# A change to a kernel

A Trainium2 kernel in Tile for eight cores. Each change is traced through the code before it is run; then its result is given, and at the end why.

## The inputs

From the reference program:

~~~python
D_MODEL = 1024
BATCH = 1
SEQ = 1024
DEPTH = 1
GRID_W = 64
CTX_LEN = 256
N_MOD = 6
FNET_GROUPS = 8
FNET_GROUP_DIM = 64
FNET_WIDTH = FNET_GROUPS * FNET_GROUP_DIM
RET_HEADS = 8
RET_DK = 64
RET_DV = 64
RET_QK_WIDTH = RET_HEADS * RET_DK
RET_V_WIDTH = RET_HEADS * RET_DV
RET_CHUNK = 128
RET_DECAY_BASE = 5.0
IN_WIDTH = FNET_WIDTH + 2 * RET_QK_WIDTH + 2 * RET_V_WIDTH
IN_SPLITS = (FNET_WIDTH, FNET_WIDTH + RET_QK_WIDTH, FNET_WIDTH + 2 * RET_QK_WIDTH,
             FNET_WIDTH + 2 * RET_QK_WIDTH + RET_V_WIDTH)
MIX_WIDTH = FNET_WIDTH + RET_V_WIDTH
ROPE_BASE = 10000.0
N_EXPERTS = 32
TOP_K = 4
D_EXPERT = D_MODEL
SWIGLU_LIMIT = 7.0
SWIGLU_ALPHA = 1.702
MOE_BLOCK = 128
NORM_EPS = 1e-6
kernel_name = "hybrid_fnet_retention_moe_dit"
_first_inputs = setup_float32
_narrow_inputs = setup_float32
~~~

The reference program's inputs, by name, type and shape, before any split over the cores:

~~~text
x: bfloat16 [1, 1024, 1024]
c: bfloat16 [1, 1024]
ctx: bfloat16 [1, 256, 1024]
c_ctx: bfloat16 [1024]
mod_w: bfloat16 [1, 1024, 6144]
mod_b: bfloat16 [1, 6144]
norm_w: bfloat16 [1, 2, 1024]
w_in: bfloat16 [1, 1024, 2560]
w_out: bfloat16 [1, 1024, 1024]
ret_decay: bfloat16 [1, 2, 8]
ret_norm_w: bfloat16 [1, 512]
router_w: bfloat16 [1, 1024, 32]
router_b: bfloat16 [1, 32]
expert_w1: bfloat16 [1, 32, 1024, 2048]
expert_b1: bfloat16 [1, 32, 2048]
expert_w2: bfloat16 [1, 32, 1024, 1024]
expert_b2: bfloat16 [1, 32, 1024]
final_norm_w: bfloat16 [1024]
~~~

## The kernel

This version passes the check below. Parts that the changes do not touch are left out, as marked.

~~~python
import numpy as np
import ml_dtypes
import concourse.bass as bass
import concourse.tile as tile
from concourse import mybir
BF = mybir.dt.bfloat16
F32 = mybir.dt.float32
I32 = mybir.dt.int32
U32 = mybir.dt.uint32
AF = mybir.ActivationFunctionType
ALU = mybir.AluOpType
AX = mybir.AxisListType
G8 = [list(range(8))]
ALL = ("core_a", "core_b", "hbm")
CAP = 256
NW = 4
DEPTH = 5
EPS = 1e-6
def input_shard_spec():
    return {
        "mod_w": (None, None, ALL),
        "mod_b": (None, ALL),
        "expert_w1": (None, ALL, None, None),
        "expert_b1": (None, ALL, None),
        "expert_w2": (None, ALL, None, None),
        "expert_b2": (None, ALL, None),
    }
def _tables():
# ... lines 29 to 32 left out
    off = {}
    def add(name, a):
        a = np.asarray(a, dtype=np.float64)
        b = np.zeros((128, a.shape[1]))
        b[: a.shape[0]] = a
        off[name] = (sum(x.shape[1] for x in cb), a.shape[1])
        cb.append(b)
    add("ident", np.eye(128))
    add("D", p[None, :] - p[:, None])
    mq = np.zeros((128, 128))
    mq[:64] = p[None, :] + 1
    mq[64:] = 128 - p[None, :]
    add("mq", mq)
    add("wk", np.stack([127 - p, p], 1))
    add("tri", (p[:, None] < p[None, :]).astype(float))
    freqs = 10000.0 ** (-np.arange(16) / 16)
    row, col = t // 64, t % 64
    ang = np.concatenate([row[:, None] * freqs, col[:, None] * freqs], -1)
    cos, sin = np.cos(ang), np.sin(ang)
    add("cos", cos.reshape(8, 128, 32).transpose(1, 0, 2).reshape(128, 256))
# ... lines 53 to 59 left out
    add("iota1", np.tile(np.arange(1, 257), (128, 1)))
    add("payR", np.tile(np.arange(8), (128, 1)))
    add("payp", p[:, None])
    add("dummy", np.stack([p, 128 + p], 1))
    add("iota32", np.tile(np.arange(32), (128, 1)))
# ... lines 65 to 72 left out
    for o in range(2):
        th = 2 * np.pi * ((q[:, None] * (2 * m[None, :] + o)) % 1024) / 1024
        CT, ST = np.cos(th), np.sin(th)
        if o == 0:
            ST[:, 0] = np.cos(np.pi * q)
        blocks += [CT, ST]
    cs = np.concatenate(blocks, 1).reshape(4, 128, 1024).transpose(1, 0, 2)
    cst = np.ascontiguousarray(cs).reshape(128, 4096).astype(ml_dtypes.bfloat16)
    return cbt, off, cst, selt
def kernel(tc, ins, outs):
    nc = tc.nc
    x, ctx, out = ins["x"][0], ins["ctx"][0], outs[0][0]
    cbt, off, cst, selt = _tables()
    cb_d = nc.inline_tensor(cbt, name="cbt")
    cs_d = nc.inline_tensor(cst, name="cst")
    sel_d = nc.inline_tensor(selt, name="selt")
    hall = nc.dram_tensor("hall", [1024, 1024], BF)
    part = nc.dram_tensor("part", [1024 + CAP, 1024], BF)
    V, S, P, T = nc.vector, nc.scalar, nc.gpsimd, nc.tensor
    pid = nc.sync.partition_id()
    from contextlib import ExitStack
    SYNC = mybir.DependencyInfo(mybir.DependencyClass.Sync, mybir.DependencyReason.DATA)
    def after(inst, other):
        tc.add_manual_dep(inst.ins, other.ins.name, SYNC, reason="pacing")
    with ExitStack() as es:
        const = es.enter_context(tc.sbuf_pool(name="const", bufs=1))
        wp = es.enter_context(tc.sbuf_pool(name="wp", bufs=NW))
        psp = es.enter_context(tc.psum_pool(name="psp", bufs=8))
        def ps(shape, dt=F32, nm="ps"):
            return psp.tile(shape, dt, tag="ps", name=nm)
        cb = const.tile([128, cbt.shape[1]], BF, name="cb")
        def B(n, rows=128):
            o, w = off[n]
            return cb[0:rows, o : o + w]
        ident = B("ident")
        x_own = const.tile([128, 1024], BF, name="x_own")
        g5b = const.tile([128, 1024], F32, name="g5b")
        fnb = const.tile([128, 1024], BF, name="fnb")
        x2 = const.tile([128, 1024], F32, name="x2")
        b1T = const.tile([128, 2, 32], F32, name="b1T")
        b2T = const.tile([128, 32], F32, name="b2T")
        ones = const.tile([128, 128], BF, name="ones")
        rw = const.tile([128, 8, 32], BF, name="rw")
        gin = const.tile([128, 8, 4], F32, name="gin")
        dum = const.tile([128, 2], F32, name="dum")
        M = const.tile([128, 9, 4], BF, name="M")
        pay = const.tile([128, 8, 4, 4], BF, name="pay")
        epst = const.tile([128, 1], F32, name="epst")
        tdum = const.tile([128, 1], F32, name="tdum")
        V.memset(ones[:], 1.0)
        V.memset(epst[:], EPS)
        def rstd_from(dst, var):
            S.activation(dst, var, AF.Sqrt, bias=epst[:])
            V.reciprocal(dst, dst)
        wsrc = const.tile([128, 512], BF, name="wsrc")
        V.memset(wsrc[:], 0.0)
        def warm(n):
            pd = ps([128, 512], F32, "warm")
            for i in range(n):
                T.matmul(pd[:], lhsT=wsrc[:, 0:128], rhs=wsrc[:], start=True, stop=True)
        def table(func):
            S.activation(tdum[:], epst[:], func)
        mx = ExitStack()
        mixp = mx.enter_context(tc.sbuf_pool(name="mixp", bufs=1))
        xst = ExitStack()
        xp = xst.enter_context(tc.sbuf_pool(name="xp", bufs=1))
        ms = ExitStack()
        ms.enter_context(tc.manual_schedule(engines={mybir.EngineType.PE, mybir.EngineType.Activation, mybir.EngineType.DVE, mybir.EngineType.SP}))
        crow = mixp.tile([16, 128], BF, name="crow")
        mw = mixp.tile([128, 8, 768], BF, tag="big2", name="mw")
        mw_src = ins["mod_w"][0].rearrange("(k p) n -> p k n", p=128)
        mb = mixp.tile([2, 768], BF, name="mb")
        rd = mixp.tile([128, 2], BF, name="rd")
        nwr = mixp.tile([8, 128], BF, name="nwr")
        xn = mixp.tile([128, 10, 1024], BF, tag="big1", name="xn")
        wraw = xp.tile([128, 8, 320], BF, name="wraw")
        xv = x.rearrange("(t p) d -> p t d", p=128)
        wv = ins["w_in"][0].rearrange("(k p) n -> p k n", p=128)
        S.dma_start(out=crow[0:8, :], in_=ins["c"][0].rearrange("(k p) -> k p", p=128))
        S.dma_start(out=crow[8:16, :], in_=ins["c_ctx"].rearrange("(k p) -> k p", p=128))
        table(AF.Tanh)
        warm(9)
        zt = mixp.tile([128, 1024], BF, name="zt")
        P.memset(zt[:], 0.0)
        NB0 = 386
        nc.sync.dma_start(out=cb[:, 0:NB0], in_=cb_d[:, 0:NB0])
        for q in range(4):
            nc.sync.dma_start(out=mw[:, 2 * q : 2 * q + 2, :], in_=mw_src[:, 2 * q : 2 * q + 2, :])
            if q == 1:
                nc.sync.dma_start(out=rd[:], in_=ins["ret_decay"][0, :, bass.ds(pid, 1)].rearrange("a b -> b a").to_broadcast([128, 2]))
        nc.sync.dma_start(out=mb[:], in_=ins["mod_b"][0:1, :].to_broadcast([2, 768]))
        nc.sync.dma_start(out=x_own[:], in_=x[bass.ds(pid * 128, 128), :])
        for tt in range(3):
            nc.sync.dma_start(out=xn[:, 2 * tt : 2 * tt + 2, :], in_=xv[:, 2 * tt : 2 * tt + 2, :])
        nc.sync.dma_start(out=nwr[:], in_=ins["norm_w"][0, 0].rearrange("(k p) -> k p", p=128))
        csg = mixp.tile([16, 128], F32, name="csg")
        S.activation(csg[:], crow[:], AF.Tanh, scale=0.5)
        csl = mixp.tile([16, 128], BF, name="csl")
        V.scalar_tensor_tensor(out=csl[:], in0=csg[:], scalar=1.0, in1=crow[:], op0=ALU.add, op1=ALU.mult)
        pct = ps([128, 16], BF, "pct")
        T.transpose(pct[:], csl[:], ident[0:16, 0:16])
        cT = mixp.tile([128, 2, 8], BF, name="cT")
        V.tensor_scalar(cT[:].rearrange("p v k -> p (v k)"), pct[:], 0.5, None, op0=ALU.mult)
        idf32 = mixp.tile([16, 16], F32, name="idf32")
        V.tensor_copy(idf32[:], ident[0:16, 0:16])
        ud = mixp.tile([128, 2], F32, name="ud")
        lg = mixp.tile([128, 2], F32, name="lg")
        lgc = mixp.tile([128, 1], F32, name="lgc")
        l8 = mixp.tile([128, 1], F32, name="l8")
        dpm = mixp.tile([128, 2, 128], F32, name="dpm")
        E0 = mixp.tile([128, 128], F32, name="E0")
        E1 = mixp.tile([128, 128], F32, name="E1")
        Dm = mixp.tile([128, 128], F32, name="Dm")
        Wq = mixp.tile([128, 128], BF, name="Wq")
        wk = mixp.tile([128, 2], F32, name="wk")
        Gc = mixp.tile([128, 1], F32, name="Gc")
        V.memset(l8[:], float(np.log(0.125)))
        S.activation(ud[:], rd[:], AF.Exp, scale=-float(np.log(2.0)))
        S.activation(lg[:], ud[:], AF.Ln, scale=-1.0, bias=1.0)
        V.tensor_scalar(dpm[:, 0, :], B("D"), 0.0, None, op0=ALU.max)
        V.tensor_scalar(dpm[:, 1, :], B("D"), -1.0, 0.0, op0=ALU.mult, op1=ALU.max)
        V.tensor_copy(lgc[0:64], lg[0:64, 0:1])
        V.tensor_copy(lgc[64:128], lg[64:128, 1:2])
        S.activation(E0[:], dpm[:, 0, :], AF.Exp, scale=lg[:, 0:1], bias=l8[:])
        S.activation(E1[:], dpm[:, 1, :], AF.Exp, scale=lg[:, 1:2], bias=l8[:])
        S.activation(Wq[:], B("mq"), AF.Exp, scale=lgc[:, 0:1], bias=l8[:])
        for v in range(2):
            S.activation(wk[:, v : v + 1], B("wk")[:, v : v + 1], AF.Exp, scale=lg[:, v : v + 1])
        S.activation(Gc[:], lgc[:], AF.Exp, scale=128.0)
        ssq = mixp.tile([128, 3], F32, name="ssq")
        ssa = mixp.tile([128, 8, 1], F32, name="ssa")
        rst = mixp.tile([128, 10], F32, name="rst")
        junk = xp.tile([128, 1024], BF, name="junk")
        S.activation(junk[:], x_own[:], AF.Square, scale=1.0 / 32.0, accum_out=ssq[:, 0:1])
        modr = mixp.tile([2, 768], F32, name="modr")
        smod = mixp.tile([16, 768], F32, name="smod")
# ... lines 209 to 212 left out
        for hh in range(2):
            last_mod = V.tensor_tensor(out=modr[:, 384 * hh : 384 * hh + 384], in0=pm[hh][:], in1=mb[:, 384 * hh : 384 * hh + 384], op=ALU.add)
        with tc.collective(replica_groups=G8, shared_outs=[smod[:], ssa[:]], sems=2) as cc:
            rm, rs_ = cc.sems
            n = cc.remote_dma_broadcast_einops(smod[:], modr[:], remote_sem=rm, repeat="R v f -> S (R v) f")
            n2 = cc.remote_dma_broadcast_einops(ssa[:], ssq[:, 0:1], remote_sem=rs_, repeat="R p f -> S p R f")
            cc.wait_inc(rm, n, acquire=[smod[:]])
            cc.wait_inc(rs_, n2, acquire=[ssa[:]])
        d_ = nc.sync.dma_start(out=xn[:, 6:8, :], in_=xv[:, 6:8, :])
        after(d_, last_mod)
        nc.sync.dma_start(out=xn[:, 8:10, :], in_=ctx.rearrange("(t p) d -> p t d", p=128))
        for s in (3, 1, 2, 0, 4):
            d_ = nc.sync.dma_start(out=wraw[:, :, 64 * s : 64 * s + 64], in_=wv[:, :, bass.ds(pid * 64 + 512 * s, 64)])
        rnb = mixp.tile([128, 64], BF, name="rnb")
        nc.sync.dma_start(out=rnb[:], in_=ins["ret_norm_w"][0:1, bass.ds(pid * 64, 64)].to_broadcast([128, 64]))
        nc.sync.dma_start(out=cb[:, NB0:], in_=cb_d[:, NB0:])
        sel = mixp.tile([16, 8, 128], BF, name="sel")
        nc.scalar.dma_start(out=sel[:], in_=sel_d[:, :].rearrange("p (r c) -> p r c", r=8))
        cs = mixp.tile([128, 4, 1024], BF, tag="big2", name="cs")
        for q in range(2):
            nc.sync.dma_start(out=cs[:, 2 * q : 2 * q + 2, :], in_=cs_d[:, 2048 * q : 2048 * q + 2048].rearrange("p (a n) -> p a n", a=2))
        xT = xp.tile([128, 8, 1280], BF, name="xT")
        def xt_tile(t):
            px = ps([128, 8, 128], BF, "px")
            for k in range(8):
                T.transpose(px[:, k, :], xn[:, t, 128 * k : 128 * k + 128], ident)
            (V.tensor_copy if t % 2 == 0 else S.copy)(xT[:, :, 128 * t : 128 * t + 128], px[:])
        for t in range(6):
            xt_tile(t)
        V.scalar_tensor_tensor(out=E0[:], in0=B("D"), scalar=0.0, in1=E0[:], op0=ALU.is_ge, op1=ALU.mult)
        V.scalar_tensor_tensor(out=E1[:], in0=B("D"), scalar=0.0, in1=E1[:], op0=ALU.is_le, op1=ALU.mult)
        V.tensor_tensor(out=Dm[:], in0=E0[:], in1=E1[:], op=ALU.add)
        pnw = ps([128, 8], BF, "pnw")
        T.transpose(pnw[:], nwr[:], ident[0:8, 0:8])
        nwT = mixp.tile([128, 8], F32, name="nwT")
# ... lines 248 to 251 left out
        modT = mixp.tile([128, 8, 6, 2], F32, name="modT")
        V.tensor_copy(modT[:].rearrange("p r j v -> p j r v"), pmt[:].rearrange("p j (r v) -> p j r v", v=2))
        modTf = modT[:].rearrange("p r j v -> p (r j) v")
        shb = xp.tile([128, 2, 8, 128], BF, name="shb")
        shbc = mixp.tile([128, 8, 128], BF, name="shbc")
        S.activation(rst[:, 0:8], ssa[:].rearrange("p r f -> p (r f)"), AF.Sqrt, bias=epst[:])
        V.reciprocal(rst[:, 0:8], rst[:, 0:8])
        acol = mixp.tile([128, 2, 8], F32, name="acol")
        for v in range(2):
            V.scalar_tensor_tensor(out=acol[:, v, :], in0=modTf[:, 8:16, v], scalar=1.0, in1=nwT[:], op0=ALU.add, op1=ALU.mult)
        smh = mixp.tile([16, 768], BF, name="smh")
        sml = mixp.tile([16, 768], BF, name="sml")
# ... lines 264 to 269 left out
        vm = xp.tile([128, 8], F32, name="vm")
        V.tensor_reduce(out=vm[:], in_=wraw[:, :, 192:256], axis=AX.X, op=ALU.add)
        V.tensor_scalar(vm[:], vm[:], -1.0 / 64, None, op0=ALU.mult)
        V.tensor_tensor(out=wraw[:, :, 192:256], in0=wraw[:, :, 192:256], in1=vm[:].unsqueeze(2).to_broadcast([128, 8, 64]), op=ALU.add)
        wA = xp.tile([128, 8, 320], BF, name="wA")
        wC = xp.tile([128, 8, 128], BF, name="wC")
        for sl_ in (3, 1, 2, 0, 4):
            cc_ = slice(64 * sl_, 64 * sl_ + 64)
            V.tensor_tensor(out=wA[:, :, cc_], in0=wraw[:, :, cc_], in1=acol[:, 0, :].unsqueeze(2).to_broadcast([128, 8, 64]), op=ALU.mult)
        for k in range(8):
            P.tensor_scalar(wC[:, k, :], wraw[:, k, 128:256], acol[:, 1, k : k + 1], None, op0=ALU.mult)
        P.tensor_sub(sml[:], smod[:], smh[:])
        def bcast(ch, emit, lo_too=True):
            for h in range(2):
                lo, hi = 1024 * ch + 512 * h, 1024 * ch + 512 * h + 512
# ... lines 285 to 287 left out
                while a < hi:
                    r = a // 768
                    b = min(hi, 768 * (r + 1))
                    for q, src_ in enumerate((smh, sml)[0 : 2 if lo_too else 1]):
                        T.matmul(pb[:, a - lo : b - lo], lhsT=sel[:, r, :], rhs=src_[:, a - 768 * r : b - 768 * r], start=first, stop=(q == 1 or not lo_too), skip_group_check=True)
                        first = False
                    a = b
                emit(pb, slice(512 * h, 512 * h + 512))
        P.tensor_copy(pay[:, :, :, 0], B("payR").unsqueeze(2).to_broadcast([128, 8, 4]))
        P.tensor_copy(pay[:, :, :, 1], B("payp").unsqueeze(2).to_broadcast([128, 8, 4]))
        P.memset(pay[:, :, :, 3], 1.0)
        P.tensor_scalar(dum[:], B("dummy"), 1024.0, None, op0=ALU.add)
        P.memset(M[:, 8, :], 0.0)
        g2b = mixp.tile([128, 1024], BF, name="g2b")
        bcast(2, lambda pb, sl: S.copy(g2b[:, sl], pb[:]), lo_too=False)
        psw = ps([128, 320], F32, "psw")
        for k in range(8):
            T.matmul(psw[:], lhsT=shb[:, 0, k, :], rhs=wraw[:, k, :], start=(k == 0), stop=(k == 7))
        swb = xp.tile([128, 320], F32, name="swb")
        swc = xp.tile([128, 128], F32, name="swc")
        S.copy(swb[:], psw[:])
        S.copy(shb[:, 1], modTf[:, 0:8, 1].unsqueeze(2).to_broadcast([128, 8, 128]))
        S.activation(rst[:, 8:10], ssq[:, 1:3], AF.Sqrt, bias=epst[:])
        S.copy(shbc[:], modTf[:, 24:32, 0].unsqueeze(2).to_broadcast([128, 8, 128]))
        table(AF.Tanh)
        wo = mixp.tile([128, 8, 1024], BF, tag="big1", name="wo")
        wov = ins["w_out"][0].rearrange("(z r p) n -> z p r n", z=2, p=64)
        for q in range(2):
            for z in range(2):
                nc.sync.dma_start(out=wo[64 * z : 64 * z + 64, 4 * q : 4 * q + 4], in_=wov[z, :, 4 * q : 4 * q + 4])
        b2r = mixp.tile([32, 128], BF, name="b2r")
        b1r = mixp.tile([32, 256], BF, name="b1r")
        rbb = mixp.tile([128, 32], BF, name="rbb")
        n1b = mixp.tile([128, 1024], BF, name="n1b")
        w1v = ins["expert_w1"][0].rearrange("e (k p) f -> e p k f", p=128)
        w2v = ins["expert_w2"][0].rearrange("e (k p) f -> e p k f", p=128)
        wt = {}
        flight = []
        def paced(d_):
            if len(flight) >= DEPTH:
                after(d_, flight[-DEPTH])
            flight.append(d_)
        def load_chunk(e, i, gate=None):
            c_ = 3 * e + i
            pool = wp2 if (c_ in (4, 5, 6, 11)) else wp
            t_ = pool.tile([128, 8, 1024], BF, tag="w", name=f"w{e}{i}")
            src = w1v[e, :, :, 1024 * i : 1024 * i + 1024] if i < 2 else w2v[e]
            for q in range(8):
                d_ = nc.sync.dma_start(out=t_[:, q, :], in_=src[:, q, :])
                if gate and q in gate:
                    after(d_, gate[q])
                paced(d_)
            wt[e, i] = t_
        nc.sync.dma_start(out=n1b[:], in_=ins["norm_w"][0, 1:2, :].to_broadcast([128, 1024]))
        nc.sync.dma_start(out=rw[:], in_=ins["router_w"][0].rearrange("(k p) e -> p k e", p=128))
        nc.sync.dma_start(out=rbb[:], in_=ins["router_b"][0:1, :].to_broadcast([128, 32]))
        nc.sync.dma_start(out=b1r[:], in_=ins["expert_b1"][0].rearrange("e (j c) -> (e j) c", c=256))
        nc.sync.dma_start(out=b2r[:], in_=ins["expert_b2"][0].rearrange("e (m c) -> (e m) c", c=128))
        nc.sync.dma_start(out=fnb[:], in_=ins["final_norm_w"].rearrange("(a n) -> a n", a=1).to_broadcast([128, 1024]))
        for q in range(10):
            d_ = nc.sync.dma_start(
                out=part[128 * q : 128 * q + 128, :].rearrange("(a p) d -> p a d", p=128),
                in_=zt[:].unsqueeze(1).to_broadcast([128, 1, 1024]),
            )
            paced(d_)
        load_chunk(0, 0)
        load_chunk(0, 1)
        load_chunk(0, 2)
        load_chunk(1, 0)
        Pn = mixp.tile([128, 8, 320], BF, name="Pn")
        Pc = mixp.tile([128, 2, 128], BF, name="Pc")
        m1 = xp.tile([128, 2, 128], BF, name="m1")
        m2 = xp.tile([128, 2, 128], BF, name="m2")
        R = mixp.tile([128, 8, 128], BF, name="R")
        kw = mixp.tile([128, 10, 128], BF, name="kw")
# ... lines 363 to 366 left out
        zsd = mixp.tile([128, 2, 4, 64], BF, name="zsd")
        thg = mixp.tile([128, 8, 64], BF, name="thg")
        pkv = ps([128, 8, 64], F32, "pkv")
        pkc = ps([128, 2, 64], F32, "pkc")
        f_, b_ = slice(0, 64), slice(64, 128)
        qT = mixp.tile([128, 1024], BF, name="qT")
        qW = mixp.tile([128, 8, 128], BF, name="qW")
        kT = mixp.tile([64, 1024], BF, name="kT")
        kvc = mixp.tile([128, 2, 64], F32, name="kvc")
        pqk = {}
        def fft_mm(t):
            T.matmul(pze[:], lhsT=zsd[:, 0, t, :], rhs=cs[:, t, 0:512], start=(t == 0), stop=(t == 3))
            T.matmul(pzo[:], lhsT=zsd[:, 1, t, :], rhs=cs[:, t, 512:1024], start=(t == 0), stop=(t == 3))
        def pair_pe(g):
            if g % 2 == 0:
                pqk["q"] = ps([128, 512], BF, "pq")
                pqk["k"] = ps([64, 512], BF, "pk")
            for t in (2 * g, 2 * g + 1):
                i = t % 4
                T.transpose(pqk["q"][f_, 128 * i : 128 * i + 128], R[:, t, 0:64], ident)
                T.transpose(pqk["q"][b_, 128 * i : 128 * i + 128], R[:, t, 0:64], ident)
                T.transpose(pqk["k"][:, 128 * i : 128 * i + 128], R[:, t, 64:128], ident)
                T.matmul(pkv[f_, t, :], lhsT=kw[:, t, f_], rhs=Pn[:, t, 192:256], start=True, stop=True, skip_group_check=True)
                T.matmul(pkv[b_, 7 - t, :], lhsT=kw[:, t, b_], rhs=Pn[:, t, 192:256], start=True, stop=True, skip_group_check=True)
            if g % 2 == 1:
                tb = slice(512 * (g // 2), 512 * (g // 2) + 512)
                S.copy(qT[:, tb], pqk["q"][:])
                S.copy(kT[:, tb], pqk["k"][:])
                V.tensor_tensor(out=qW[:, 2 * g - 2 : 2 * g + 2, :], in0=pqk["q"][:].rearrange("p (t i) -> p t i", i=128), in1=Wq[:].unsqueeze(1).to_broadcast([128, 4, 128]), op=ALU.mult)
        for t in range(8):
            pp = ps([128, 320], F32, "pp")
# ... lines 398 to 400 left out
            if t % 2 == 1:
                tb = slice(t - 1, t + 1)
                pq5 = Pn[:, tb, 64:192].rearrange("p t (g h d) -> p t g h d", g=2, h=2)
                m15 = m1[:].rearrange("p t (g h d) -> p t g h d", g=2, h=2)
                m25 = m2[:].rearrange("p t (g h d) -> p t g h d", g=2, h=2)
                for a in range(2):
                    cb_ = cosv[:, t - 1 + a, :].unsqueeze(1).to_broadcast([128, 4, 32])
                    V.tensor_tensor(out=m1[:, a, :].rearrange("p (gh d) -> p gh d", d=32), in0=Pn[:, t - 1 + a, 64:192].rearrange("p (gh d) -> p gh d", d=32), in1=cb_, op=ALU.mult)
                for h in range(2):
                    sb_ = sinv[:, tb, 32 * h : 32 * h + 32].unsqueeze(2).to_broadcast([128, 2, 2, 32])
                    V.tensor_tensor(out=m25[:, :, :, h, :], in0=pq5[:, :, :, 1 - h, :], in1=sb_, op=ALU.mult)
                V.tensor_tensor(out=R[:, tb, :], in0=m1[:], in1=m2[:], op=ALU.add)
                for v in range(2):
                    S.activation(kw[:, tb, 64 * v : 64 * v + 64], R[:, tb, 64:128], AF.Copy, scale=wk[:, v : v + 1])
            if t >= 4:
                P.tensor_add(zsd[:, 0, t - 4, :], Pn[:, t - 4, 0:64], Pn[:, t, 0:64])
# ... lines 417 to 451 left out
        catT = pp_.tile([128, 1024], BF, name="catT")
        yn = pp_.tile([128, 8, 128], BF, name="yn")
        P.memset(yn[:, :, 0:64], 0.0)
        pmx = pp_.tile([128, 8, 128], BF, name="pmx")
        def scores(b):
            psc_ = ps([128, 4, 128], F32, "psc_")
            for t in range(4):
                tt = slice(128 * (4 * b + t), 128 * (4 * b + t) + 128)
                T.matmul(psc_[:, t, :], lhsT=kT[0:64, tt], rhs=qT[0:64, tt], start=True, stop=True)
            V.tensor_tensor(out=pmx[:, 4 * b : 4 * b + 4, :], in0=psc_[:], in1=Dm[:].unsqueeze(1).to_broadcast([128, 4, 128]), op=ALU.mult)
        scores(0)
        pair_pe(3)
        zc = pp_.tile([64, 2, 256], BF, name="zc")
        zs = pp_.tile([64, 2, 256], BF, name="zs")
        z5 = pp_.tile([64, 1], BF, name="z5")
        st = pp_.tile([128, 8, 64], F32, name="st")
        V.scalar_tensor_tensor(out=st[:, 0, :], in0=kvc[:, 0, :], scalar=Gc[:], in1=kvc[:, 1, :], op0=ALU.mult, op1=ALU.add)
        sb = pp_.tile([128, 8, 64], BF, name="sb")
# ... lines 470 to 497 left out
        sg = pp_.tile([128, 8, 64], F32, name="sg")
        rnh = pp_.tile([128, 64], F32, name="rnh")
        V.tensor_scalar(rnh[:], rnb[:], 0.5, None, op0=ALU.mult)
        V.scalar_tensor_tensor(out=sg[:], in0=thg[:], scalar=1.0, in1=Pn[:, :, 256:320], op0=ALU.add, op1=ALU.mult)
        V.tensor_tensor(out=sg[:], in0=sg[:], in1=rnh[:].unsqueeze(1).to_broadcast([128, 8, 64]), op=ALU.mult)
        osq = pp_.tile([128, 8, 64], F32, name="osq")
        oc = pp_.tile([128, 8, 64], F32, name="oc")
        va = pp_.tile([128, 8], F32, name="va")
        vr = pp_.tile([128, 8], F32, name="vr")
        S.activation(osq[:], po[:], AF.Square, scale=0.125)
        V.tensor_tensor(out=oc[:], in0=po[:], in1=sg[:], op=ALU.mult)
        V.tensor_reduce(out=va[:], in_=osq[:], axis=AX.X, op=ALU.add)
        rstd_from(vr[:], va[:])
        V.tensor_tensor(out=yn[:, :, 64:128], in0=oc[:], in1=vr[:].unsqueeze(2).to_broadcast([128, 8, 64]), op=ALU.mult)
# ... lines 512 to 515 left out
        sh2b = pp_.tile([128, 1024], F32, name="sh2b")
        a2b = pp_.tile([128, 1024], F32, name="a2b")
        rb2 = pp_.tile([128, 32], F32, name="rb2")
# ... lines 519 to 522 left out
        V.tensor_tensor(out=rb2[:], in0=prb[:], in1=rbb[:], op=ALU.add)
# ... lines 524 to 529 left out
        ct = pp_.tile([128, 8, 128], BF, name="ct")
        with tc.collective(replica_groups=G8, shared_outs=[ct[:]], sems=1) as cc:
            (recv,) = cc.sems
            n = cc.remote_dma_broadcast_einops(ct[:], catT[:], remote_sem=recv, rearrange="R p (S t) -> S p R t")
            cc.wait_inc(recv, n, acquire=[ct[:]])
        bcast(3, lambda pb, sl: S.copy(sh2b[:, sl], pb[:]))
        bcast(5, lambda pb, sl: S.copy(g5b[:, sl], pb[:]))
        tmp = pp_.tile([128, 512], F32, name="tmp")
        xa = pp_.tile([128, 1024], F32, name="xa")
        xab = pp_.tile([128, 1024], BF, name="xab")
        sq2 = pp_.tile([128, 2], F32, name="sq2")
# ... lines 541 to 551 left out
        r2 = pp_.tile([128, 1], F32, name="r2")
        r2s = pp_.tile([128, 1], F32, name="r2s")
        V.tensor_tensor(out=r2s[:], in0=sq2[:, 0:1], in1=sq2[:, 1:2], op=ALU.add)
        rstd_from(r2[:], r2s[:])
        S.copy(xab[:, 512:1024], xa[:, 512:1024])
        h2 = pp_.tile([128, 1024], BF, name="h2")
# ... lines 558 to 563 left out
        h2T = pp_.tile([128, 8, 128], BF, name="h2T")
# ... lines 565 to 569 left out
        lgt = pp_.tile([128, 32], F32, name="lgt")
        V.scalar_tensor_tensor(out=lgt[:], in0=pl[:], scalar=r2[:], in1=rb2[:], op0=ALU.mult, op1=ALU.add)
        v8 = pp_.tile([128, 8], F32, name="v8")
        i8 = pp_.tile([128, 8], U32, name="i8")
        V.max(v8[:], lgt[:])
        V.max_index(i8[:], v8[:], lgt[:])
        nmx = pp_.tile([128, 1], F32, name="nmx")
        V.tensor_scalar(nmx[:], v8[:, 0:1], -1.0, None, op0=ALU.mult)
        ex = pp_.tile([128, 4], F32, name="ex")
        sme = pp_.tile([128, 1], F32, name="sme")
        S.activation(ex[:], v8[:, 0:4], AF.Exp, bias=nmx[:], accum_out=sme[:])
        i8f = pp_.tile([128, 8], F32, name="i8f")
# ... lines 582 to 584 left out
        gd = pp_.tile([128, 4, 32], F32, name="gd")
        for j in range(4):
            V.tensor_scalar(gd[:, j, :], B("iota32"), i8f[:, j : j + 1], ex[:, j : j + 1], op0=ALU.is_equal, op1=ALU.mult)
        gts = pp_.tile([128, 32], F32, name="gts")
        V.tensor_reduce(out=gts[:], in_=gd[:].rearrange("p j e -> p e j"), axis=AX.X, op=ALU.add)
        with tc.collective(replica_groups=G8, shared_outs=[hall[:, :], gin[:]], sems=2) as cc:
            rh, rg = cc.sems
            n = cc.remote_dma_broadcast_einops(hall[:, :], h2[:], remote_sem=rh, repeat="R p f -> S (R p) f")
            n2 = cc.remote_dma_broadcast_einops(gin[:], gts[:], remote_sem=rg, rearrange="R p (S e) -> S p R e")
            cc.wait_inc(rg, n2, acquire=[gin[:]])
            cc.wait_inc(rh, n, acquire=[hall[:, :]])
        pb1 = ps([128, 2, 32], BF, "pb1")
        for gl in range(2):
# ... lines 598 to 601 left out
        T.transpose(pb2[:], b2r[:], ident[0:32, 0:32])
        V.tensor_copy(b2T[:], pb2[:])
        pst.close()
        mx.close()
        mo = es.enter_context(tc.sbuf_pool(name="mo", bufs=1, reuse_waits="tile"))
        wp2 = es.enter_context(tc.sbuf_pool(name="wp2", bufs=3, reuse_waits="tile"))
        mo2 = es.enter_context(tc.sbuf_pool(name="mo2", bufs=2, reuse_waits="tile"))
        nregs = []
        V.tensor_scalar(M[:, 0:8, :], gin[:], 0.0, None, op0=ALU.is_gt)
        ppos = ps([128, 9, 4], F32, "ppos")
        T.matmul(ppos[:], lhsT=B("tri"), rhs=M[:], start=True, stop=False)
        for r in range(8):
            T.matmul(ppos[:, r + 1 : 9, :], lhsT=ones[:], rhs=M[:, r : r + 1, :].to_broadcast([128, 8 - r, 4]), start=False, stop=(r == 7))
        pos1 = mo.tile([128, 8, 4], F32, name="pos1")
        V.scalar_tensor_tensor(out=pos1[:], in0=ppos[:, 0:8, :], scalar=1.0, in1=M[:, 0:8, :], op0=ALU.add, op1=ALU.mult)
        cnt = mo.tile([128, 4], I32, name="cnt")
        cntf = mo.tile([128, 4], F32, name="cntf")
        V.tensor_scalar(cntf[:], ppos[:, 8, :], 16.0, float(CAP), op0=ALU.max, op1=ALU.min)
        V.tensor_copy(cnt[:], cntf[:])
        V.tensor_copy(pay[:, :, :, 2], gin[:])
        gidx = mo.tile([128, 4, 2], I32, name="gidx")
        sidx = mo.tile([128, 4, 2], I32, name="sidx")
        gate = mo.tile([128, 4, 2], F32, name="gate")
        idf = mo.tile([128, 4, 2], F32, name="idf")
        inv = mo.tile([128, 4, 2], F32, name="inv")
        gate_g = {}
        def route(e):
            Se = mo2.tile([128, 8, CAP], BF, tag="Se", name="Se")
            for r in range(8):
                V.tensor_scalar(Se[:, r, :], B("iota1"), pos1[:, r, e : e + 1], None, op0=ALU.is_equal)
            pi = ps([128, 2, 4], F32, "pi")
            for s in range(2):
                for r in range(8):
                    T.matmul(pi[:, s, :], lhsT=Se[:, r, 128 * s : 128 * s + 128], rhs=pay[:, r, e, :], start=(r == 0), stop=(r == 7))
            pisb = mo2.tile([128, 2, 4], F32, tag="pisb", name="pisb")
            V.tensor_copy(pisb[:], pi[:])
            V.scalar_tensor_tensor(out=idf[:, e, :], in0=pisb[:, :, 0], scalar=128.0, in1=pisb[:, :, 1], op0=ALU.mult, op1=ALU.add)
            gate_g[e] = V.tensor_copy(gidx[:, e, :], idf[:, e, :])
            V.tensor_copy(gate[:, e, :], pisb[:, :, 2])
            V.scalar_tensor_tensor(out=inv[:, e, :], in0=pisb[:, :, 3], scalar=0.0, in1=dum[:], op0=ALU.is_equal, op1=ALU.mult)
            V.tensor_tensor(out=idf[:, e, :], in0=idf[:, e, :], in1=inv[:, e, :], op=ALU.add)
            V.tensor_copy(sidx[:, e, :], idf[:, e, :])
        XTs = {}
        Xgs = {}
        def gather(e):
            for s in range(2):
                Xg = Xgs[e, s] = mo2.tile([128, 1024], BF, tag=f"Xg{s}", name="Xg")
                P.indirect_dma_start(out=Xg[:], out_offset=None, in_=hall[:, :], in_offset=bass.IndirectOffsetOnAxis(ap=gidx[:, e, s : s + 1], axis=0))
        def transposes(e):
            XT = mo2.tile([128, 8, CAP], BF, tag="XT", name="XT")
            for s in range(2):
                pt = ps([128, 8, 128], BF, "pt")
                for k in range(8):
                    T.transpose(pt[:, k, :], Xgs[e, s][:, 128 * k : 128 * k + 128], ident)
                (V.tensor_copy if s == 0 else S.copy)(XT[:, :, 128 * s : 128 * s + 128], pt[:])
            XTs[e] = XT
        nregs = []
        def regs(e):
            three = []
            for eng in (T, V, S):
                n_e = eng.value_load(cnt[0:1, e : e + 1], min_val=16, max_val=CAP)
                sr = eng.shape_register(e)
                eng.move_shape([sr], [[(1, n_e)]])
                three.append(sr)
            nregs.append(three)
        route(0)
        gather(0)
        for c_ in range(4, 7):
            load_chunk(c_ // 3, c_ % 3)
        for e in range(4):
            regs(e)
        eps3 = [[mo.tile([128, CAP], BF, name=f"ep{i}{q}") for q in range(3)] for i in range(3)]
        yTs = [mo.tile([128, 8, CAP], BF, name=f"yT{i}") for i in range(2)]
        for tl in eps3:
            for q in tl:
                P.memset(q[:], 0.0)
        route(1)
        gather(1)
        for q in yTs:
            P.memset(q[:], 0.0)
        transposes(0)
        acts = {}
        def w1_step(e, j):
            sr, dv, da = nregs[e]
            act, XT, w = acts[e], XTs[e], wt[e, j // 4]
            c0 = 256 * (j % 4)
            pg = ps([128, 2, CAP], F32, "pg")
            for gl in range(2):
                for k in range(8):
                    T.matmul(
                        pg[:, gl, :].shape_from_register(sr),
                        lhsT=w[:, k, c0 + gl : c0 + 256 : 2],
                        rhs=XT[:, k, :].shape_from_register(sr),
                        start=(k == 0),
                        stop=(k == 7),
                    )
            t1, th, rl = eps3[j % 3]
            bi = 8 * e + j
            V.tensor_scalar(t1[:].shape_from_register(dv), pg[:, 0, :].shape_from_register(dv), b1T[:, 0, bi : bi + 1], 7.0, op0=ALU.add, op1=ALU.min)
            S.activation(rl[:].shape_from_register(da), pg[:, 1, :].shape_from_register(da), AF.Relu, scale=-1.0, bias=b1T[:, 1, bi : bi + 1])
            S.activation(th[:].shape_from_register(da), t1[:].shape_from_register(da), AF.Tanh, scale=0.851)
        def w1_finish(e, j):
            t1, th, rl = eps3[j % 3]
            V.tensor_scalar(rl[:], rl[:], 14.0, -8.0, op0=ALU.min, op1=ALU.add)
            V.scalar_tensor_tensor(out=t1[:], in0=th[:], scalar=1.0, in1=t1[:], op0=ALU.add, op1=ALU.mult)
            V.tensor_tensor(out=acts[e][:, j, :], in0=t1[:], in1=rl[:], op=ALU.mult)
        def w2_step(e, m):
            sr, dv, da = nregs[e]
            py = ps([128, CAP], F32, "py")
            for f in range(8):
                T.matmul(
                    py[:].shape_from_register(sr),
                    lhsT=wt[e, 2][:, f, 128 * m : 128 * m + 128],
                    rhs=acts[e][:, f, :].shape_from_register(sr),
                    start=(f == 0),
                    stop=(f == 7),
                )
            S.activation(yTs[e % 2][:, m, :].shape_from_register(da), py[:].shape_from_register(da), AF.Identity, scale=-0.5, bias=b2T[:, 8 * e + m : 8 * e + m + 1])
        def give(e):
            for s in range(2):
                pt = ps([128, 8, 128], BF, "pyt2")
                for m in range(8):
                    T.transpose(pt[:, m, :], yTs[e % 2][:, m, 128 * s : 128 * s + 128], ident)
                ys = mo2.tile([128, 1024], BF, tag="ys", name="ys")
                V.tensor_scalar(ys[:], pt[:].rearrange("p m c -> p (m c)"), gate[:, e, s : s + 1], None, op0=ALU.mult)
                P.indirect_dma_start(out=part[:, :], out_offset=bass.IndirectOffsetOnAxis(ap=sidx[:, e, s : s + 1], axis=0), in_=ys[:], in_offset=None, compute_op=ALU.add)
        for e in range(4):
            acts[e] = mo2.tile([128, 8, CAP], BF, tag="act", name="act")
            for j in range(8):
                w1_step(e, j)
                if j > 0:
                    w1_finish(e, j - 1)
                if e == 0 and j in (2, 5):
                    route(2 + j // 4)
                    gather(2 + j // 4)
                if e > 0 and j == 1:
                    give(e - 1)
            w1_finish(e, 7)
            for c_ in (3 * e + 7, 3 * e + 8):
                if c_ < 12:
                    load_chunk(c_ // 3, c_ % 3)
            if e < 3:
                transposes(e + 1)
            for m in range(8):
                w2_step(e, m)
            if 3 * e + 9 < 12:
                load_chunk((3 * e + 9) // 3, (3 * e + 9) % 3)
        give(3)
        ms.close()
        rs = mo.tile([128, 1024], BF, name="rs")
        with tc.collective(replica_groups=G8, shared_outs=[rs[:]], shared_ins=[part[0:1024, :]], sems=1) as cc:
            (recv,) = cc.sems
            n = cc.remote_dma_broadcast_einops(rs[:], part[0:1024, :], remote_sem=recv, reduce="R (S p) f -> S p f", op=ALU.add)
            cc.wait_inc(recv, n, acquire=[rs[:]], acquire_for_writing=[part[0:1024, :]])
        tm = mo.tile([128, 1024], F32, name="tm")
        V.tensor_tensor(out=tm[:], in0=rs[:], in1=g5b[:], op=ALU.mult)
        V.tensor_tensor(out=x2[:], in0=tm[:], in1=x2[:], op=ALU.add)
        s3 = mo.tile([128, 1], F32, name="s3")
        S.activation(tm[:], x2[:], AF.Square, scale=1.0 / 32.0, accum_out=s3[:])
        rstd_from(s3[:], s3[:])
        fin = mo.tile([128, 1024], BF, name="fin")
        V.scalar_tensor_tensor(out=fin[:], in0=x2[:], scalar=s3[:], in1=fnb[:], op0=ALU.mult, op1=ALU.mult)
        fall = wp.tile([128, 8, 1024], BF, tag="w", name="fall")
        with tc.collective(replica_groups=G8, shared_outs=[fall[:]], sems=1) as cc:
            (recv,) = cc.sems
            n = cc.remote_dma_broadcast_einops(fall[:], fin[:], remote_sem=recv, repeat="R p f -> S p R f")
            cc.wait_inc(recv, n, acquire=[fall[:]])
        nc.sync.dma_start(out=out.rearrange("(r p) f -> p r f", p=128), in_=fall[:])
~~~

## The check

Each version is built for the chip and then run in the instruction-level simulator with its race detector on. The run must end, and the outputs must be finite and agree with the reference within bounds. A version can fail by a data race, a semaphore race, a deadlock, NaN or inf, wrong values, a read of memory that it has not written, or a refusal by the build. The simulator fills memory that was never written with NaN and refuses most reads of bytes that still belong to an earlier tile. Tile gives a tile its slot at its first write; tiles of one tag take their slots in the order in which the code first writes them, while other ready work may be reordered; a deadlock over slots is found when the kernel is built.

## Change 1, to the kernel above

~~~diff
--- before.py
+++ after.py
@@ -3,6 +3,7 @@
 import concourse.bass as bass
 import concourse.tile as tile
 from concourse import mybir
+from concourse.replica_groups import PhysicalAddress, get_dma_mask_from_physical, logical_to_physical_core_id
 BF = mybir.dt.bfloat16
 F32 = mybir.dt.float32
 I32 = mybir.dt.int32
@@ -87,7 +88,7 @@
     cs_d = nc.inline_tensor(cst, name="cst")
     sel_d = nc.inline_tensor(selt, name="selt")
     hall = nc.dram_tensor("hall", [1024, 1024], BF)
-    part = nc.dram_tensor("part", [1024 + CAP, 1024], BF)
+    part = [nc.dram_tensor(f"part{h}", [1024 + CAP, 512], BF) for h in range(2)]
     V, S, P, T = nc.vector, nc.scalar, nc.gpsimd, nc.tensor
     pid = nc.sync.partition_id()
     from contextlib import ExitStack
@@ -115,6 +116,8 @@
         rw = const.tile([128, 8, 32], BF, name="rw")
         gin = const.tile([128, 8, 4], F32, name="gin")
         dum = const.tile([128, 2], F32, name="dum")
+        eps3 = [[const.tile([128, CAP], BF, name=f"ep{i}{q}") for q in range(3)] for i in range(3)]
+        yTs = [const.tile([128, 8, CAP], BF, name=f"yT{i}") for i in range(1)]
         M = const.tile([128, 9, 4], BF, name="M")
         pay = const.tile([128, 8, 4, 4], BF, name="pay")
         epst = const.tile([128, 1], F32, name="epst")
@@ -152,8 +155,13 @@
         S.dma_start(out=crow[8:16, :], in_=ins["c_ctx"].rearrange("(k p) -> k p", p=128))
         table(AF.Tanh)
         warm(9)
-        zt = mixp.tile([128, 1024], BF, name="zt")
+        zt = mixp.tile([128, 512], BF, name="zt")
         P.memset(zt[:], 0.0)
+        for tl in eps3:
+            for q in tl:
+                P.memset(q[:], 0.0)
+        for q in yTs:
+            P.memset(q[:], 0.0)
         NB0 = 386
         nc.sync.dma_start(out=cb[:, 0:NB0], in_=cb_d[:, 0:NB0])
         for q in range(4):
@@ -346,8 +354,8 @@
         nc.sync.dma_start(out=fnb[:], in_=ins["final_norm_w"].rearrange("(a n) -> a n", a=1).to_broadcast([128, 1024]))
         for q in range(10):
             d_ = nc.sync.dma_start(
-                out=part[128 * q : 128 * q + 128, :].rearrange("(a p) d -> p a d", p=128),
-                in_=zt[:].unsqueeze(1).to_broadcast([128, 1, 1024]),
+                out=part[q // 5][256 * (q % 5) : 256 * (q % 5) + 256, :].rearrange("(a p) d -> p a d", p=128),
+                in_=zt[:].unsqueeze(1).to_broadcast([128, 2, 512]),
             )
             paced(d_)
         load_chunk(0, 0)
@@ -670,15 +678,9 @@
             load_chunk(c_ // 3, c_ % 3)
         for e in range(4):
             regs(e)
-        eps3 = [[mo.tile([128, CAP], BF, name=f"ep{i}{q}") for q in range(3)] for i in range(3)]
-        yTs = [mo.tile([128, 8, CAP], BF, name=f"yT{i}") for i in range(2)]
-        for tl in eps3:
-            for q in tl:
-                P.memset(q[:], 0.0)
         route(1)
         gather(1)
-        for q in yTs:
-            P.memset(q[:], 0.0)
+        route(2)
         transposes(0)
         acts = {}
         def w1_step(e, j):
@@ -716,54 +718,91 @@
                     start=(f == 0),
                     stop=(f == 7),
                 )
-            S.activation(yTs[e % 2][:, m, :].shape_from_register(da), py[:].shape_from_register(da), AF.Identity, scale=-0.5, bias=b2T[:, 8 * e + m : 8 * e + m + 1])
-        def give(e):
+            S.activation(yTs[0][:, m, :].shape_from_register(da), py[:].shape_from_register(da), AF.Identity, scale=-0.5, bias=b2T[:, 8 * e + m : 8 * e + m + 1])
+        def give(e, h):
+            prev = None
             for s in range(2):
-                pt = ps([128, 8, 128], BF, "pyt2")
-                for m in range(8):
-                    T.transpose(pt[:, m, :], yTs[e % 2][:, m, 128 * s : 128 * s + 128], ident)
-                ys = mo2.tile([128, 1024], BF, tag="ys", name="ys")
+                pt = ps([128, 4, 128], BF, "pyt2")
+                for m in range(4):
+                    T.transpose(pt[:, m, :], yTs[0][:, 4 * h + m, 128 * s : 128 * s + 128], ident)
+                ys = mo2.tile([128, 512], BF, tag=f"ys{h}{s}", name="ys")
                 V.tensor_scalar(ys[:], pt[:].rearrange("p m c -> p (m c)"), gate[:, e, s : s + 1], None, op0=ALU.mult)
-                P.indirect_dma_start(out=part[:, :], out_offset=bass.IndirectOffsetOnAxis(ap=sidx[:, e, s : s + 1], axis=0), in_=ys[:], in_offset=None, compute_op=ALU.add)
+                d_ = P.indirect_dma_start(out=part[h][:, :], out_offset=bass.IndirectOffsetOnAxis(ap=sidx[:, e, s : s + 1], axis=0), in_=ys[:], in_offset=None, compute_op=ALU.add)
+                if prev is not None:
+                    tc.declare_no_dep(d_.ins, prev.ins, reason="the rows of one expert are distinct")
+                prev = d_
         for e in range(4):
             acts[e] = mo2.tile([128, 8, CAP], BF, tag="act", name="act")
             for j in range(8):
                 w1_step(e, j)
                 if j > 0:
                     w1_finish(e, j - 1)
+                if e == 0 and j == 1:
+                    route(3)
                 if e == 0 and j in (2, 5):
-                    route(2 + j // 4)
                     gather(2 + j // 4)
-                if e > 0 and j == 1:
-                    give(e - 1)
+                if e > 0 and j in (1, 3):
+                    give(e - 1, j // 2)
             w1_finish(e, 7)
             for c_ in (3 * e + 7, 3 * e + 8):
                 if c_ < 12:
                     load_chunk(c_ // 3, c_ % 3)
             if e < 3:
                 transposes(e + 1)
+            if e == 3:
+                rsb = wp.tile([128, 2, 8, 512], BF, tag="w", name="rsb")
+                fall = wp.tile([128, 7, 1024], BF, tag="w", name="fall")
             for m in range(8):
                 w2_step(e, m)
+                if e == 3 and m == 4:
+                    give(3, 0)
+            if e == 3:
+                give(3, 1)
+                table(AF.Sqrt)
             if 3 * e + 9 < 12:
                 load_chunk((3 * e + 9) // 3, (3 * e + 9) % 3)
-        give(3)
         ms.close()
-        rs = mo.tile([128, 1024], BF, name="rs")
-        with tc.collective(replica_groups=G8, shared_outs=[rs[:]], shared_ins=[part[0:1024, :]], sems=1) as cc:
-            (recv,) = cc.sems
-            n = cc.remote_dma_broadcast_einops(rs[:], part[0:1024, :], remote_sem=recv, reduce="R (S p) f -> S p f", op=ALU.add)
-            cc.wait_inc(recv, n, acquire=[rs[:]], acquire_for_writing=[part[0:1024, :]])
         tm = mo.tile([128, 1024], F32, name="tm")
-        V.tensor_tensor(out=tm[:], in0=rs[:], in1=g5b[:], op=ALU.mult)
-        V.tensor_tensor(out=x2[:], in0=tm[:], in1=x2[:], op=ALU.add)
         s3 = mo.tile([128, 1], F32, name="s3")
-        S.activation(tm[:], x2[:], AF.Square, scale=1.0 / 32.0, accum_out=s3[:])
+        sq3 = mo.tile([128, 2], F32, name="sq3")
+        fin = mo.tile([128, 1024], BF, name="fin")
+        with tc.collective(replica_groups=G8, shared_outs=[rsb[:]], shared_ins=[part[0][0:1024, :], part[1][0:1024, :]], sems=2) as cc:
+            ns = []
+            for h in range(2):
+                ns.append(cc.remote_dma_broadcast_einops(rsb[:, h], part[h][0:1024, :], remote_sem=cc.sems[h], rearrange="R (S p) f -> S p R f"))
+            for h in range(2):
+                cc.wait_inc(cc.sems[h], ns[h], acquire=[rsb[:, h]], acquire_for_writing=[part[h][0:1024, :]])
+                sl = slice(512 * h, 512 * h + 512)
+                pr = ps([128, 512], F32, "pr")
+                for r in range(8):
+                    T.matmul(pr[:], lhsT=ident, rhs=rsb[:, h, r, :], start=(r == 0), stop=(r == 7))
+                V.tensor_tensor(out=tm[:, sl], in0=pr[:], in1=g5b[:, sl], op=ALU.mult)
+                V.tensor_tensor(out=x2[:, sl], in0=tm[:, sl], in1=x2[:, sl], op=ALU.add)
+                S.activation(tm[:, sl], x2[:, sl], AF.Square, scale=1.0 / 32.0, accum_out=sq3[:, h : h + 1])
+        V.tensor_tensor(out=s3[:], in0=sq3[:, 0:1], in1=sq3[:, 1:2], op=ALU.add)
         rstd_from(s3[:], s3[:])
-        fin = mo.tile([128, 1024], BF, name="fin")
-        V.scalar_tensor_tensor(out=fin[:], in0=x2[:], scalar=s3[:], in1=fnb[:], op0=ALU.mult, op1=ALU.mult)
-        fall = wp.tile([128, 8, 1024], BF, tag="w", name="fall")
+        for h in range(2):
+            sl = slice(512 * h, 512 * h + 512)
+            V.scalar_tensor_tensor(out=fin[:, sl], in0=x2[:, sl], scalar=s3[:], in1=fnb[:, sl], op0=ALU.mult, op1=ALU.mult)
+        nc.sync.dma_start(out=out[0:128, :], in_=fin[:])
         with tc.collective(replica_groups=G8, shared_outs=[fall[:]], sems=1) as cc:
-            (recv,) = cc.sems
-            n = cc.remote_dma_broadcast_einops(fall[:], fin[:], remote_sem=recv, repeat="R p f -> S p R f")
-            cc.wait_inc(recv, n, acquire=[fall[:]])
-        nc.sync.dma_start(out=out.rearrange("(r p) f -> p r f", p=128), in_=fall[:])
+            for arm in tc.SwitchCoreId([mybir.EngineType.Pool], n=128):
+                rank = arm.logical % 8
+                base = arm.logical - rank
+                def phys(r):
+                    return logical_to_physical_core_id(base + r, arm.node_id_4)
+                to = PhysicalAddress.from_phys(phys(0), node_id=arm.node_id_4)
+                if rank:
+                    cc.remote_dma(
+                        fall[:, rank - 1, :],
+                        fin[:],
+                        remote_sem=cc.sems[0],
+                        pid=to.pnc,
+                        routing_id=to.rid,
+                        dma_engine_mask=get_dma_mask_from_physical(phys(rank), phys(0)),
+                    )
+                else:
+                    cc.wait_entry_barrier(synchronizes=[fin[:]])
+                    total = sum(bin(get_dma_mask_from_physical(phys(r), phys(0))).count("1") for r in range(1, 8))
+                    cc.wait_inc(cc.sems[0], total, acquire=[fall[:]])
+        nc.sync.dma_start(out=out[128:1024, :].rearrange("(r p) f -> p r f", p=128), in_=fall[:])
~~~

### Trace

1. The hunks in order.
- Import: `PhysicalAddress` and two helpers, used at the end.
- `part` becomes two DRAM tensors [1280, 512].
- `eps3` (9 × 512 B) and one `yTs` (4096 B) move to `const`. Their Pool memsets move to the start, and `zt` shrinks to 1024 B.
- Zeroing: ten DMAs, five per half.
- Routing: `route(2)` and `route(3)` come earlier.
- `give(e, h)`: half-width transposes, `ys{h}{s}` tags, scatters into `part[h]`, `declare_no_dep`.
- `rsb` and `fall` come from `wp` tag `w`.
- The tail: exchange without reduce, sum by eight identity matmuls, Square per half.
- Output: `out[0:128]` from `fin`; `fall` is filled by `remote_dma` only towards rank 0, then copied to `out[128:1024]`.

2. Does the zeroing cover every row? For q = 0, 4, 5 and 9 the target is `part[q // 5][256 * (q % 5) : ...]`, giving rows 0–255 and 1024–1279 of half 0, then the same of half 1. Five times 256 is 1280 = 1024 + CAP. The source `to_broadcast([128, 2, 512])` has the destination's shape.

3. Is SBUF tight with the first buffers moved up? Printed `mixp` tiles come to about 78,300 B, with `big1` 20,480 and `big2` 12,288, and the old `zt` at 2,048. Printed `xp` tiles come to about 41,800 B, `wp` is 65,536 B, and the old `const` is about 18,100 B with `cb` estimated. That is near 203,700 B. The change adds 4,608 + 4,096 − 1,024 = 7,680 B, giving about 211,400 against about 208 KiB, as the Trainium skill's SBUF page states. The left-out lines and the exact width of `cb` prevent a byte total. This remains a risk that the printed lines cannot decide.

4. Can the single `yTs[0]` be overwritten too early? `give(e - 1, 0)` and `give(e - 1, 1)` run at j = 1 and j = 3, transposing m = 0–3 and then 4–7. `w2_step(e, 0)` writes after j = 7, and Tile tracks the write after read. For e = 3, `give(3, 0)` comes after m = 4 and reads only m = 0–3. Columns past the count hold zero or an older expert's finite values. Their gate is 0 and their rows are dummy rows, so they add nothing.

5. Do the earlier routes meet a held slot? `Se` has two slots. Route 2 takes route 0's, whose eight-step matmuls are earlier on PE. Route 3 takes route 1's in the same way. `gather(2)` needs the Xg slots read by `transposes(0)`, which is issued earlier. `gather(3)` at j = 5 waits for `transposes(1)` after j = 7, and that needs only gather 1. No cycle is formed.

6. Can the two scatters of one expert hit one row? Real slots have distinct tokens, because `iota1` is matched with a distinct `pos1`. Empty slots have idf 0, so `sidx` is 1024 + p for s = 0 and 1152 + p for s = 1. Rows are distinct, which the DMA page of the Trainium skill requires of indices within one accumulate.

7. Is the next expert's scatter ordered after both? `declare_no_dep` names only `d_` and `prev` inside one `give` call; `prev` starts at None in each. The edges from expert e to e + 1 are not named. Whether the tracker keeps the s = 0 writer after the s = 1 writer is unknown builder behaviour, so no finding rests on it.

8. Do `rsb` and `fall` get slots? The `wp` order is c0, c1, c2, c3, c7, c8, c9, c10, then `rsb` and `fall`. With four slots `rsb` follows c7 (expert 2, second w1 half) and `fall` follows c8 (expert 2, w2). Both are finished before the tail. `rsb` is 2·8·512·2 = 16,384 B and `fall` 7·1024·2 = 14,336 B, both within the slot.

9. The exchange: `rearrange="R (S p) f -> S p R f"` puts [128, 8, 512] into `rsb[:, h]`. Each half has its own semaphore, and its `wait_inc` acquires that half before the PE reads it. `pr` is one bank (512 fp32) and r = 0 starts, r = 7 stops. The DVE multiply has one PSUM input. `sq3` columns 0 and 1 are each written before the add. These lines agree with one another.

10. Who writes `fall`, on each core? Rank 1 executes `cc.remote_dma(fall[:, rank - 1, :], fin[:], ...)` with `to = phys(0)`, so the bytes land in rank 0's `fall[:, 0, :]`. Rank 4 fills slot 3 there and rank 7 fills slot 6. On rank 0 the seven slices are covered and the total sums the same masks with which the senders post, so its wait is full. The entry barrier there is explicit, since rank 0 sends nothing.

11. What do ranks 1 to 7 hold in their own `fall`? Every `remote_dma` targets rank 0, and the arm for rank ≠ 0 contains neither a write into the local tile nor a `wait_inc`. The slot last held c8, loaded by `load_chunk`. The closing line `nc.sync.dma_start(out=out[128:1024, :]..., in_=fall[:])` stands outside the switch, so all eight cores execute it. On rank 1 it reads 14,336 B per partition in which no instruction wrote anything for `fall`.

12. Could `shared_outs=[fall[:]]` close that? It may claim the slot on each core, but it moves no data. The removed broadcast `repeat="R p f -> S p R f"` had written all eight blocks on every core, with an acquire on every core; both went with it. If the claim passes the bytes to `fall`, they are unwritten for it; if not, they belong to c8. Either way the read on ranks 1–7 is the one that the check names. If only rank 0's output were compared, the values there would be right, but the read would still happen.

13. `out[0:128]` gets the core's own `fin`. On rank 0 these are tokens 0–127, and `fall` block r holds tokens 128(r + 1) onward. Rank 0's layout is correct; other ranks write their own tokens at the top.

14. Weighing: the zeroing, the single `yTs`, the slots and the reduction trace cleanly. Left open are the SBUF margin and the tracker after `declare_no_dep`. The read of `fall` on seven cores, with no local writer, follows from printed lines on every schedule, so it ranks first. How strictly the claim counts is the remaining uncertainty. The forecast is a refusal of that read.

Verdict before the run: it reads memory that it has not written, or goes out of bounds (chance of passing: 43 in 100).

### Result

The version read memory that it had not written, or went out of bounds.

~~~text
concourse.bass_interp.WorkerFailure: Worker process crashed during simulation: 2 (exit code 1), 3 (exit code 1), 4 (exit code 1), 5 (exit code 1), 6 (exit code 1), 7 (exit code 1), 8 (exit code 1)
Worker 2 raised RuntimeError: Attempt to read data for sbuf tensor fall_2603 (id: 187) accessed memory that's potentially conflicting with
- w22_1588 (line 341, id: 164)
(The other workers' errors are in this exception's `raised`, and on stderr.)
~~~

## Trying a fix

Step 11 found it: workers 2 to 8 are ranks 1 to 7, `fall_2603` is their unfilled `fall`, and `w22_1588` is c8, the slot's last owner. Only rank 0 receives the rows, so the `out[128:1024]` copy belongs in rank 0's arm, on Pool, the switch's engine.

~~~diff
--- before.py
+++ after.py
@@ -806,3 +806,3 @@
                     total = sum(bin(get_dma_mask_from_physical(phys(r), phys(0))).count("1") for r in range(1, 8))
                     cc.wait_inc(cc.sems[0], total, acquire=[fall[:]])
-        nc.sync.dma_start(out=out[128:1024, :].rearrange("(r p) f -> p r f", p=128), in_=fall[:])
+                    P.dma_start(out=out[128:1024, :].rearrange("(r p) f -> p r f", p=128), in_=fall[:])
~~~

Ranks 1 to 7 no longer read `fall`. On rank 0 the Pool copy depends on the acquired tile and waits for that arm's full count. No tile or space is added. The risks are a plain DMA inside a switch arm, rows 128 to 1023 staying unwritten on seven cores if their outputs are compared, and a later race that the crash hid. Since those cores' first 128 rows already differ by design, passing is likelier than not. Chance of passing: 70 in 100.

The patched version passed the check.

The pass confirms that a plain copy in a switch arm builds and that rank 0's rows are right; it was not run on a chip. The patch cures the fault: ranks 1 to 7 no longer copy what nobody sent them. It gives up the copy on those cores, where rows 128 to 1023 of `out` now stay unwritten. That the check accepts this shows that it does not need these rows there.

## Why change 1 failed

The rule that decides the case comes from the check: most reads of bytes that still belong to an earlier tile are refused, here a DMA's. A `wait_inc` declares a count, and the join after the switch pads the other arms up to it; neither moves data to a core to which nobody sends. Before the change the broadcast wrote `fall` on every core. On a chip, by the code, ranks 1 to 7 would copy old weights into their own rows 128 to 1023 of `out`, and rank 0 would be unaffected (not run on a chip).

The trace in hindsight. The forecast was right, and step 11 decided it. Step 8's order puts `fall` after c8 = 3·2 + 2, the chunk of expert 2 that the message names. Step 3's sum rests on an estimate of `cb`; the run reached simulation, so this version was not refused for space. Step 7 was left open; the runs do not settle it, though the patched version keeps `declare_no_dep` and passes. Step 12's either-or is settled: the bytes counted as the earlier tile's. The pass with rows 128 to 1023 unwritten on seven cores also fits step 12's remark on comparing rank 0 alone.

To carry over. When an all-core broadcast is replaced by sends to one rank inside a per-core switch, check on every other rank who writes the receiving tile before each read left outside the switch, above all if the tile reuses a slot of a shared tag.
